# A change to a kernel

A Trainium2 kernel in Tile. Each change is traced through the code before it is run; then its result is given, and at the end why.

## The inputs

From the reference program:

~~~python
D_MODEL = 1024
BATCH = 1
SEQ = 1024
DEPTH = 2
GRID_W = 64
CTX_LEN = 256
W_A = 256
H_A = 4
DH_A = 64
HGRN_CHUNK = 16
W_B = 384
H_B = 4
DH_B = 96
MLSTM_CHUNK = 64
W_C = 384
H_C = 6
DH_C = 64
WIN_ROWS = 8
WIN_COLS = 16
W_MIX = W_A + W_B + W_C
ROPE_BASE = 10000.0
EPS = 1e-6
SPLITS = (('a_q', W_A), ('a_ff', W_A), ('a_fb', W_A), ('a_i', W_A), ('a_z', W_A),
          ('b_q', W_B), ('b_k', W_B), ('b_v', W_B), ('b_o', W_B), ('b_z', W_B), ('b_g', 4 * H_B),
          ('c_q', W_C), ('c_k', W_C), ('c_v', W_C), ('c_z', W_C))
P_IN = 5 * W_A + 5 * W_B + 4 * H_B + 4 * W_C
kernel_name = 'hybrid_hgrn2_mlstm_natten_block'
_drawn_inputs = setup_inputs
def setup_inputs(seed: int = 0) -> dict:
    key = jax.random.key(seed)
    ks = jax.random.split(key, 16)
    nrm = jax.random.normal
    f32 = jnp.float32
    gate_b = jnp.concatenate([0.1 * nrm(ks[12], (DEPTH, 2, H_B), f32),
                              3.0 + 0.5 * nrm(ks[13], (DEPTH, 2, H_B), f32)], axis=1)
    return {
        'x': nrm(ks[0], (BATCH, SEQ, D_MODEL), f32),
        'c': nrm(ks[1], (BATCH, D_MODEL), f32),
        'ctx': nrm(ks[2], (BATCH, CTX_LEN, D_MODEL), f32),
        'c_ctx': nrm(ks[3], (D_MODEL,), f32),
        'w_mod': 0.5 * D_MODEL ** -0.5 * nrm(ks[4], (DEPTH, D_MODEL, 3 * D_MODEL), f32),
        'b_mod': 0.02 * nrm(ks[5], (DEPTH, 3 * D_MODEL), f32),
        'g_pre': 1.0 + 0.02 * nrm(ks[6], (DEPTH, D_MODEL), f32),
        'g_post': 1.0 + 0.02 * nrm(ks[7], (DEPTH, D_MODEL), f32),
        'w_in': D_MODEL ** -0.5 * nrm(ks[8], (DEPTH, D_MODEL, P_IN), f32),
        'w_out': W_MIX ** -0.5 * nrm(ks[9], (DEPTH, W_MIX, D_MODEL), f32),
        'hgrn_lb': 0.5 * nrm(ks[10], (DEPTH, 2, W_A), f32),
        'hgrn_gn': 1.0 + 0.02 * nrm(ks[11], (DEPTH, W_A), f32),
        'mlstm_gate_b': gate_b,
        'mlstm_gn': 1.0 + 0.02 * nrm(ks[14], (DEPTH, W_B), f32),
        'na_rpb': 0.02 * nrm(ks[15], (DEPTH, H_C, 2 * WIN_ROWS - 1, 2 * WIN_COLS - 1), f32),
    }
def setup_inputs(seed=0):
    import zlib
    import numpy as np
    out = dict(_drawn_inputs(seed))
    spreads = {}
    factors = {'g_pre': 3.484,
     'g_post': 6.747,
     'hgrn_lb': 4.275,
     'hgrn_gn': 8.0,
     'mlstm_gn': 8.0,
     'na_rpb': 8.0}
    for name, (base, spread) in spreads.items():
        noise = np.random.default_rng([zlib.crc32(name.encode()), seed]).standard_normal(out[name].shape)
        drawn = base * np.exp(spread * noise) if base else spread * noise
        out[name] = __import__('jax').numpy.asarray(drawn.astype(out[name].dtype))
    for name, factor in factors.items():
        out[name] = (out[name] * factor).astype(out[name].dtype)
    return out
~~~

## The kernel

This version passes the check below. Parts that the changes do not touch are left out, as marked.

~~~python
import math
from itertools import zip_longest
from contextlib import ExitStack, nullcontext
import numpy as np
import concourse.bass as bass
import concourse.tile as tile
from concourse import mybir
F32 = mybir.dt.float32
F32R = mybir.dt.float32r
U8 = mybir.dt.uint8
BF16 = mybir.dt.bfloat16
AF = mybir.ActivationFunctionType
ALU = mybir.AluOpType
PSUM = bass.MemoryType.PSUM
DRAM = bass.MemoryType.DRAM
P = 128
D = 1024
KD = 8
T = 1024
TC = 256
TA = T + TC
PR = 4000
NT = TA // P
NCX = TC // P
LA = 64
NCH = TA // LA
# ... lines 27 to 30 left out
HB, DB = 4, 96
HA, DA = 4, 64
HC, DC = 6, 64
LEVELS = (1, 2, 4, 8, 16, 32)
KC0 = (0, 8, 24, 40)
KCW = (24, 32, 32, 24)
NWIN = 12 * 32
WW = 608
MT = 36
ORDER = ("p0 p1 v q0 p2 f0 f1 p3 q1 f2 f3 G0 G1 e0 G2 c0 d0 G3 e1 G4 c1 d1 e2 G5 c2 d2 G6 G7 W",) * 2
ORDER = ORDER[0] + "".join(f" o{t}" for t in range(10)), ORDER[1] + "".join(f" o{t}" for t in range(2, 10))
PC0 = 50
HG = [sum(1 << 3 * k + g for g in range(3) for k in range(8) if c[g] >> k & 1) for c in ((0, 127, 85), (0, 255, 85))]
PB = 2
S0 = 3
# ... lines 46 to 52 stand in the diff
    with ctx:
        _build(ctx, tc, nc, I, out, dbg, upto)
def _build(ctx, tc, nc, I, out, dbg, upto):
    pool = lambda name, bufs, **k: ctx.enter_context(tc.tile_pool(name=name, bufs=bufs, **k))
    cst = pool("cst", 1)
    sm = pool("sm", 2)
    wp = pool("wp", 7)
    hxp = pool("hxp", 1)
    wk = pool("wk", 1)
    pp = pool("pp", 2, space=PSUM)
    pb = pool("pb", 2, space=PSUM)
    pm = pool("pm", 2, space=PSUM)
    dr = pool("dr", 1, space=DRAM)
    V, A, G, PE = nc.vector, nc.scalar, nc.gpsimd, nc.tensor
    def wt(i, shape, name, dtype=F32):
        return wk.tile(shape, dtype, tag=f"s{i}", name=name)
    def wpt(tag, name, dtype=F32):
        return wp.tile([P, WW], dtype, tag=tag, name=name, bufs={"wh": 7, "wl": 6, "wr": 2}[tag])
    def tqt(name, n=512):
        return sm.tile([P, n], F32, tag="tq", name=name, bufs=3)
    def ahead(n):
        return tc.high_priority(offset=n) if n else nullcontext()
    x1d = dr.tile([TA, D], F32, name="x1d")
    yTd = [dr.tile([D, TA], F32, name=f"yTd{l}") for l in range(2)]
    gTd = [dr.tile([D, TA], F32, name=f"gTd{l}") for l in range(2)]
    ggd = [dr.tile([KD, 2, P], F32, name=f"ggd{l}") for l in range(2)]
    qsd = [dr.tile([2 * P, TA], F32, name=f"qsd{l}") for l in range(2)]
    fsd = [dr.tile([2, HA, P, TA], F32, name=f"fsd{l}") for l in range(2)]
    vsd = [dr.tile([2, P, NT, P], F32, name=f"vsd{l}") for l in range(2)]
    rwd = [dr.tile([8, TA], F32, name=f"rwd{l}") for l in range(2)]
# ... lines 83 to 89 left out
    def load_x(l, t):
        x = wt(XS[l][t], [P, D], f"xi{l}_{t}")
# ... lines 92 to 97 left out
    ones = cst.tile([P, LA], F32, name="ones")
# ... lines 99 to 104 left out
    A.activation(cth, cc, AF.Tanh, scale=0.5)
    V.scalar_tensor_tensor(cc, cth, 1.0, cc, op0=ALU.add, op1=ALU.mult)
    V.tensor_scalar(cc, cc, 0.5, None, op0=ALU.mult)
# ... lines 108 to 115 left out
    lmask = cst.tile([P, len(LEVELS), LA], U8, name="lmask")
# ... lines 117 to 123 left out
    V.memset(lk[:, 0], -math.log(2.0))
# ... lines 125 to 127 left out
    A.activation(sp, sp, AF.Ln, bias=1.0)
    V.scalar_tensor_tensor(sp, dd, 0.0, sp, op0=ALU.min, op1=ALU.subtract)
    V.tensor_tensor(dd, sp, dd, op=ALU.subtract)
    V.tensor_scalar(lk[:, 1], dd, -math.log(2.0), None, op0=ALU.add)
# ... lines 132 to 134 left out
    def constants():
        nc.sync.dma_start(rot0, I["rot0"])
        nc.sync.dma_start(rot1, I["rot1"])
        t = tqt("lmaskf")[:, 0:len(LEVELS) * LA].rearrange("p (l t) -> p l t", t=LA)
# ... lines 139 to 146 left out
    for l in range(2):
        mv.append(cst.tile([P, 2, KD, 2], F32, name=f"mv{l}"))
        gm.append(cst.tile([P, KD, 2], F32, name=f"gm{l}"))
# ... lines 150 to 152 left out
        A.activation(dst, src, AF.Identity, bias=bmod[:, l, j:j + 1], scale=gpp[:, l, s - 1, k:k + 1] if s else 1.0)
    def gate_row(l):
        ps = pm.tile([P, 512], F32, tag="pm", name=f"gmps{l}")
        PE.transpose(ps[0:2 * KD, 0:P], gm[l].rearrange("p k w -> p (k w)"), ident)
        gr = sm.tile([2 * KD, P], F32, tag="On", name=f"gr{l}", bufs=1)
        V.tensor_copy(gr, ps[0:2 * KD, 0:P])
        nc.sync.dma_start(ggd[l].rearrange("k w c -> (k w) c"), gr)
    def silu_row(dst, th):
        A.activation(th, dst, AF.Tanh, scale=0.5)
        V.scalar_tensor_tensor(dst, th, 1.0, dst, op0=ALU.add, op1=ALU.mult)
        V.tensor_scalar(dst, dst, 0.5, None, op0=ALU.mult)
    def dots(dst, w, rows, junk):
        for i, r in enumerate(rows):
# ... lines 166 to 172 left out
            rows = sm.tile([P, 2, RQ], F32, tag="tg", name=f"crows{i0}", bufs=1)
# ... lines 174 to 191 left out
    pace = [0.0, math.inf]
    def spare(n):
        for _ in range(n):
# ... lines 195 to 202 left out
    def norm(l, t, x):
        if l == 0:
            junk = pb.tile([P, D], F32, tag="pb", name=f"xj{l}_{t}") if t < 6 else wt(10, [P, D], f"xj{l}_{t}")
# ... lines 206 to 208 left out
    class Hx:
        def __init__(self, l, xns):
            self.l, self.xns, self.parts = l, xns, {}
        def tiles(self, k):
            if k not in self.parts:
                self.parts[k] = [hxp.tile([P, TA], F32R, tag=f"h{c}{k}", name=f"h{c}{self.l}_{k}") for c in "hl"]
# ... lines 215 to 217 left out
        def transposes(self, k, t0, n, ps=None):
            if ps is None:
                nm = f"hxps{self.l}_{t0}_{k}"
                ps = pb.tile([P, D], F32, tag="pb", name=nm) if n > 4 or k % 2 else pm.tile([P, 512], F32, tag="pm", name=nm)
# ... lines 222 to 224 left out
        def spread(self, k, t0, n, ps=None):
# ... lines 226 to 230 left out
            sc, sh = mv[l][:, 1, k, w:w + 1], mv[l][:, 0, k, w:w + 1]
            for c0 in range(0, n * P, 512):
                N = min(512, n * P - c0)
                s = slice(t0 * P + c0, t0 * P + c0 + N)
                nm = f"hf{l}_{t0}_{c0}_{k}"
                if t0 == 0:
                    fu = tqt(nm)
                elif k % 2:
                    fu = wk.tile([P, 5, P], F32, tag=f"h{k // 2 % 2}", name=nm).rearrange("p a b -> p (a b)")
                else:
                    fu = sm.tile([P, NWIN + TC], F32, tag="RB", name=nm)
                A.activation(fu[:, :N], ps[:, c0:c0 + N], AF.Identity, scale=sc, bias=sh)
                V.tensor_copy(hh[:, s], fu[:, :N])
                (G if HG[l] >> k * 3 + TG.index((t0, n)) & 1 else V).tensor_tensor(hl[:, s], fu[:, :N], hh[:, s].bitcast(F32), op=ALU.subtract)
        def spreads(self, k):
            nm = f"hxps{self.l}_0_{k}"
            if k % 2:
                ps = pb.tile([P, D], F32, tag="pb", name=nm)
                pss = [ps[:, 0:512], ps[:, 512:D]]
            else:
                pss = [pm.tile([P, 512], F32, tag="pm", name=f"{nm}_{i}") for i in range(2)]
            for g, ps in zip(TG, pss):
                self.transposes(k, *g, ps)
            for g, ps in zip(TG, pss):
                self.spread(k, *g, ps)
    ev = [EV]
    clk = [0.0]
    def mm(out, lhsT, rhs, start=True, stop=True):
        n = math.prod(rhs.shape[1:])
# ... lines 260 to 267 left out
    def split(raw, wh, wl, eng=None):
        A.activation(wh, raw, AF.Copy)
        (eng or G).tensor_tensor(wl, raw, wh.bitcast(F32), op=ALU.subtract)
    pre = {}
    def load_w(slab, per, n, name, first=False):
        ws = []
        for i in range(KD // per):
            wl = wpt("wl", f"wl{name}_{i}", F32R)
            wh = wpt("wh", f"wh{name}_{i}", F32R)
            raw = (sm.tile([P, NWIN + TC], F32, tag="RB", name=f"wr{name}_{i}") if first and i > 1
                   else wpt("wr", f"wr{name}_{i}"))
            nc.sync.dma_start(raw[:, :per * n], slab[:, i * per * n:(i + 1) * per * n])
            split(raw[:, :per * n], wh[:, :per * n], wl[:, :per * n])
            for j in range(per):
                ws.append((wh[:, j * n:(j + 1) * n], wl[:, j * n:(j + 1) * n]))
# ... lines 283 to 285 left out
        ps = pp.tile([P, 512], F32, tag="pp", name=f"pp{name}_{t0}")
# ... lines 287 to 294 left out
    def proj_cm(hx, slab, groups, evac, name, m=P):
        ws = load_w(slab, 4, m, name)
        for (t0, N) in groups:
            ps = yield from cm_group(hx, ws, t0, N, m, name)
            with ahead(ev[0]):
                evac(t0, N, ps)
    def proj_tm(hx, slab, n, tiles, evac, name, lead=None, side=iter(())):
# ... lines 302 to 310 left out
        if lead:
# ... lines 312 to 317 left out
            for ps, t, _, _ in two:
                with ahead(ev[0]):
                    evac(t, ps)
        for a in tiles:
            if lead and a[0] in (2, 3):
                if a[0] == 2:
                    ps2 = pb.tile([P, 1024], F32, tag="pb", name=f"pp{name}_2")
# ... lines 325 to 333 left out
            with ahead(ev[0]):
# ... lines 335 to 337 left out
    def gate_unit(l, j, hx):
# ... lines 339 to 341 left out
        for t0, N in (LATG if l == 1 else ALLG):
            z = tqt(f"gz{l}_{j}_{t0}")
            if wo:
                ps = yield from cm_group(hx, wo, t0, N, P, f"Go{l}_{j}")
                with ahead(ev[0]):
                    A.activation(z[:, :N], ps[:, :N], AF.Tanh, scale=0.5)
            ps = yield from cm_group(hx, wz, t0, N, P, f"Gz{l}_{j}")
            with ahead(ev[0]):
# ... lines 350 to 358 left out
    S, done, at = {}, set(), {}
    def lockstep(gens, width):
        todo, ready = list(gens), {}
        while todo or ready:
            while todo and len(ready) < width:
                ready[todo.pop(0)] = clk[0]
            g = min(ready, key=ready.get)
            if ready[g] > clk[0]:
                yield ready[g] - clk[0]
            lag = next(g, None)
            if lag is None:
                del ready[g]
            else:
                ready[g] = clk[0] + lag
    late = []
    def flushing(gen):
        for lag in gen:
            while late and clk[0] >= late[0][0]:
                late.pop(0)[1]()
            yield lag
# ... lines 379 to 406 left out
                    "W": lambda: out_weights(l), "o": lambda: out_tile(l, i)}[k]()
# ... lines 408 to 426 left out
    def mlstm_gates(l):
# ... lines 428 to 431 left out
        for t0, n in TG:
            ps = pm.tile([P, 512], F32, tag="pm", name=f"gct{l}_{t0}")
# ... lines 434 to 446 left out
        A.activation(t1, t1, AF.Ln, bias=1.0)
        lf = fg
        V.scalar_tensor_tensor(lf, fg, 0.0, t1, op0=ALU.min, op1=ALU.subtract)
        f, w = slice(0, 4), slice(32, 36)
        V.tensor_tensor_scan(b, rst, lf, 0.0, op0=ALU.mult, op1=ALU.add)
        V.tensor_tensor_scan(b[w][:, ::-1], rst[w][:, ::-1], lf[w][:, ::-1], 0.0, op0=ALU.mult, op1=ALU.add)
        V.tensor_tensor_scan(m, lf, ig, 0.0, op0=ALU.add, op1=ALU.max)
# ... lines 454 to 456 left out
        bL, mE, mP, aC, dM = [sm.tile([MT, NT], F32, tag=n_, name=f"{n_}{l}", bufs=1) for n_ in ("bL", "mE", "mP", "aC", "dM")]
# ... lines 458 to 466 left out
        V.tensor_tensor(dM, bL, mE, op=ALU.subtract)
        V.tensor_tensor(aC, dM, mP, op=ALU.add)
        A.activation(aC, aC, AF.Exp)
        g = ig
        V.tensor_tensor(g, ig, b, op=ALU.subtract)
        V.tensor_tensor(b, b, m, op=ALU.subtract)
        E = t1
        G.tensor_tensor(v3(E), v3(b), mP[:, :, None].to_broadcast([MT, NT, P]), op=ALU.add)
        A.activation(E, E, AF.Exp)
# ... lines 476 to 478 left out
        A.activation(m, m, AF.Exp, scale=-1.0)
# ... lines 480 to 483 left out
        yield WAIT["gate"]
        cols = []
        for i, rr in enumerate((g, EW, m, E)):
            ps = pm.tile([P, 512], F32, tag="pm", name=f"gcp{l}_{i}")
# ... lines 488 to 493 left out
            cols.append(cl)
# ... lines 495 to 497 left out
    def mlstm_proj(l, h, hx):
# ... lines 499 to 501 left out
        if h == 0:
            GC = S["gc"] = wt((12, 10)[l], [P, NT, P], f"GC{l}")
# ... lines 504 to 508 left out
        Q = wt(par, [P, NT, DB], f"Q{l}_{h}")
        K = wt(par + 1, [P, NT, DB], f"K{l}_{h}")
        Vx = wt(par + 2, [P, NT, DB + 2], f"Vx{l}_{h}")
# ... lines 512 to 520 left out
        yield from proj_tm(hx, I["wB"][l, h - 1] if h else I["wB0"][l], n, [(t, DB if t < y0 else 0, n) for t in range(NT)], evac, f"B{l}_{h}", lead, side)
        S["p", h] = Q, K, Vx
    def lead0(hx):
        xs, ws = hx.xns, []
        def load(b):
            for q in range(4):
                ws.append(hxp.tile([P, D], F32, tag=f"h{'hl'[q % 2]}{2 * b + q // 2}", name=f"wm0_{b}_{q}"))
            for q in (2, 0, 3, 1):
                nc.sync.dma_start(ws[4 * b + q], I["w_first"][b, q])
        def mod_row(b):
            n = D // 4
            ps = pm.tile([P, 512], F32, tag="pm", name=f"modr{b}")
# ... lines 533 to 535 left out
            with ahead(ev[0]):
                A.activation(row[0:2, 0:n], ps[0:2, 0:n], AF.Copy)
            return row
        def mods(b, row):
            ps = pm.tile([P, 512], F32, tag="pm", name=f"modt{b}")
            for i in range(2):
                tr(ps[:, 2 * i:2 * i + 2], row[0:2, i * P:(i + 1) * P])
            with ahead(ev[0]):
                for i in range(2):
                    mod_done(0, KD + 2 * b + i, ps[:, 2 * i:2 * i + 2])
            for i in range(2):
                acc = sm.tile([P, 2], F32, tag="acc", name=f"acc{b}_{i}", bufs=4)
                dots(acc, ws[4 * b + 2 + i], rows, wt(10, [P, D], f"dj{b}_{i}"))
                mod_done(0, 2 * b + i, acc)
        load(0)
# ... lines 551 to 555 left out
        load(1)
        rows = []
        for w in range(2):
            cb = wt(10, [P, KD, P], f"cb{w}")
            V.tensor_copy(cb, cc[:, :, w:w + 1].to_broadcast([P, KD, P]))
            ps = pb.tile([P, D], F32, tag="pb", name=f"crow{w}")
            for i in range(KD):
                mm(ps[:, i * P:(i + 1) * P], cb[:, i, :], ident)
            r = wt((0, 2)[w], [P, D], f"crow{w}")
            A.activation(r, ps, AF.Copy)
            rows.append(r)
# ... lines 567 to 571 left out
        for b in range(2, 4):
            load(b)
        for b in range(4):
            for g, pool_, w in ((TG[0], pm, 256), (TG[1], pb, 512)):
                ps = pool_.tile([P, 2 * w], F32, tag=pool_.name, name=f"hxps0_{g[0]}_{b}")
                pss = [hx.transposes(2 * b + i, *g, ps[:, w * i:w * i + w]) for i in range(2)]
                for i in range(2):
                    hx.spread(2 * b + i, *g, pss[i])
# ... lines 580 to 592 left out
    def lead1(hx):
# ... lines 594 to 596 left out
        yield from range(KD)
    def mlstm_rotary(l, h):
        Q, K, _ = S["p", h]
        for j, X in enumerate((K, Q)):
            TM = wt(11, [P, 8, DB], f"TM{l}_{h}_{j}")
            vx = lambda a: a.rearrange("p t (x s f) -> p t x s f", x=2, s=2)
            sv, tv = vx(X[:, NCX:]), vx(TM)
# ... lines 604 to 610 left out
    def mlstm_decay(l, h):
# ... lines 612 to 614 left out
        for d in range(2):
            sg = 1 if d == 0 else -1
            w = wt((6, 12)[d], [P, NT, P], f"RB{l}_{h}_{d}")
            wv = w[:, y0:]
            nc.sync.dma_start(wv.rearrange("p c t -> p (c t)"), rwd[l][HB * d + h, y0 * P:].unsqueeze(0).to_broadcast([P, TA - y0 * P]))
# ... lines 620 to 622 left out
            D.append(w)
    def mlstm_head(l, h):
# ... lines 625 to 628 left out
        (_, ewcol, emcol, ecol), ab = S["g"]
        if ("rot", h) not in S:
# ... lines 631 to 633 left out
        D = S["D", h]
        qT = wt(7, [DB, TA], f"qT{l}_{h}")
        kT = wt(8, [DB, TA], f"kT{l}_{h}")
        for t0, n in TG:
            if t0 < y0:
                continue
            for X, dst, sc in ((Q, qT, DB ** -0.5), (K, kT, 1.0)):
                ps = pm.tile([P, 512], F32, tag="pm", name=f"qkT{l}_{h}_{t0}_{sc == 1.0}")
                for t in range(t0, t0 + n):
                    tr(ps[0:DB, (t - t0) * P:(t - t0 + 1) * P], X[:, t, :])
                A.activation(dst[:, t0 * P:(t0 + n) * P], ps[0:DB, :n * P], AF.Copy, scale=sc)
            yield WAIT["qkT"]
        Cs = [wt(9 + i, [DB, NT // 2, 2, DB + 2], f"Cs{l}_{h}_{i}") for i in range(2)]
# ... lines 647 to 650 left out
        nxt = dict(zip(ORDB, ORDB[1:]))
        for c in range(NT):
            vw = wk.tile([P, 2, DB + 2], F32, tag=f"h{c % 2}", name=f"vw{l}_{h}_{c}")
            V.tensor_tensor(vw[:, :, 0:W1], Vx[:, c, None, 0:W1].to_broadcast([P, 2, W1]),
                            ewcol[:, c, :, h:h + 1].to_broadcast([P, 2, W1]), op=ALU.mult)
            ps = pm.tile([P, 512], F32, tag="pm", name=f"ups{l}_{h}_{c}")
# ... lines 657 to 666 left out
        for c, nx in zip(ORDB[1:], ORDB[2:]):
            V.scalar_tensor_tensor(C(nx, 1), C(c, 1), ab[0:DB, HB + h, c:c + 1], C(nx, 1), op0=ALU.mult, op1=ALU.add)
        for t0, n in TG:
            if t0 < y0:
                continue
            ps = pm.tile([P, 512], F32, tag="pm", name=f"st{l}_{h}_{t0}")
# ... lines 673 to 679 left out
        def rotate_next():
            if h + 1 < HB and f"p{h + 1}" in done and ("rot", h + 1) not in S:
                S["rot", h + 1] = True
                mlstm_rotary(l, h + 1)
        rotate_next()
        if h == HB - 1:
            for u in ("q0", "f0"):
                yield u
            hgrn_load(l, 0)
        H = wt(par, [P, NT, DB], f"H{l}_{h}")
        ssq = sm.tile([P, NT], F32, tag="ssq", name=f"ssq{l}_{h}")
        def store(t0, c1):
            n = (c1 - t0) * P
            ps = pm.tile([P, 512], F32, tag="pm", name=f"yBp{l}_{h}_{t0}")
            for t in range(t0, c1):
                tr(ps[0:DB, (t - t0) * P:(t - t0 + 1) * P], H[:, t, :])
            yT = tqt(f"yB{l}_{h}_{t0}")[0:DB, 0:n]
            A.activation(yT, ps[0:DB, 0:n], AF.Copy)
            nc.sync.dma_start(yTd[l][256 + h * DB:256 + (h + 1) * DB, t0 * P:c1 * P], yT)
            if c1 == NT:
                done.add(f"b{h}")
        for c0 in range(y0, NT, 2):
            ps = pb.tile([P, 1024], F32, tag="pb", name=f"ov{l}_{h}_{c0}")
            o = ps.rearrange("p (c x d v) -> p c x d v", c=2, x=2, d=2)[:, :, :, :, 0:W1]
            nu = sm.tile([P, 2, 2, DB + 2], F32, tag="RB", name=f"nu{l}_{h}_{c0}")
# ... lines 705 to 725 left out
            if c1 in (2, 6, 10):
                late.append((clk[0] + WAIT["yB"], lambda t0=max(c1 - 4, 0), c1=c1: store(t0, c1)))
            rotate_next()
            yield WAIT["ov"]
        if h + 1 < HB:
            mlstm_decay(l, h + 1)
            if ("rot", h + 1) not in S:
                yield f"p{h + 1}"
                rotate_next()
                yield WAIT["rot"]
    def hgrn_v(l, hx):
        def evac_v(t, ps):
            v = tqt(f"av{l}_{t}")
            A.activation(v[:, 0:256], ps[:, 0:256], AF.Copy)
            nc.sync.dma_start(vsd[l].rearrange("i p t c -> p t i c")[:, t], v[:, 0:256].rearrange("p (i c) -> p i c", i=2))
        yield from proj_tm(hx, I["wA"][l], 256, [(t, 0, 256) for t in range(NT)], evac_v, f"Av{l}")
    def hgrn_q(l, p, hx):
# ... lines 743 to 745 left out
            V.scalar_tensor_tensor(tz[:, :N], tz[:, :N], 1.0, ps[:, :N], op0=ALU.add, op1=ALU.mult)
            nc.sync.dma_start(qsd[l][p * P:(p + 1) * P, t0:t0 + N], tz[:, :N])
        yield from proj_cm(hx, I["wcm"][l, 4 + p], LATG if l == 1 else ALLG, evac_q, f"Aq{l}_{p}")
    def hgrn_f(l, h, hx):
        nm = f"{l}_{h}"
        def evac_f(t0, N, ps):
            s = slice(t0, t0 + N)
            th, e = [tqt(f"{n_}{nm}_{t0}") for n_ in ("ft", "fe")]
            A.activation(th[:, :N], ps[:, :N], AF.Tanh, scale=0.5)
            A.activation(e[:, :N], th[:, :N], AF.Abs)
            A.activation(ps[:, :N], ps[:, :N], AF.Relu)
            A.activation(ps[:, :N], ps[:, :N], AF.Exp, scale=-1.0, bias=lk[:, l, h:h + 1])
            V.scalar_tensor_tensor(e[:, :N], e[:, :N], 1.0, ps[:, :N], op0=ALU.add, op1=ALU.mult)
            V.tensor_scalar(th[:, :N], th[:, :N], fa[:, l, h:h + 1], fb[:, l, h:h + 1], op0=ALU.mult, op1=ALU.add)
# ... lines 760 to 770 stand in the diff
            G.memset(KQ[w, 0:tok0], 0.0)
            G.memset(QK[f, 0:tok0], 0.0)
        nc.sync.dma_start(KQ[f], fsd[l][0, h, 0:64])
        nc.sync.dma_start(QK[w], fsd[l][0, h, 64:128])
        nc.sync.dma_start(KQ[w, tok0:], q)
        nc.sync.dma_start(QK[f, tok0:], q)
        nc.sync.dma_start(FG, fsd[l][1, h])
    def hgrn_head(l, h):
        last = l == 1
        y0 = NCX if last else 0
        tok0 = y0 * P
        f, w = slice(0, 64), slice(64, 128)
# ... lines 783 to 794 stand in the diff
                cs = slice((2 * t + e) * LA, (2 * t + e + 1) * LA)
                o = 512 * d + (t - y0) * LA // 2
                mm(ps[64 * e:64 * e + 64, o:o + LA // 2].rearrange("p (n m) -> p n m", m=m), (KQ, QK)[d][(f, w)[d], cs],
                   (QK, KQ)[d][(f, w)[d], cs].rearrange("p (n s m) -> p n s m", s=2, m=m)[:, :, 1 - d, :])
            for d in range(2):
# ... lines 800 to 814 stand in the diff
            ta, tb = [vw(FG, s_)[:, :, 0:1] for s_ in range(2)]
            for X, s_, d in ((KQ, 0, tb), (QK, 1, ta)):
                x = vw(X, s_)
                V.tensor_tensor(x, x, d.to_broadcast([P, TA // (2 * m), m]), op=ALU.mult)
            V.tensor_tensor(ta, ta, tb, op=ALU.mult)
            yield WAIT["gr"]
# ... lines 821 to 827 stand in the diff
                for ps, X, r in zip(pss, (KQ, QK), (f, w)):
                    tr(ps[:, t * LA:(t + 1) * LA], X[r, (t0 + t) * P:(t0 + t + 1) * P], r)
            for ps, r in zip(pss, (f, w)):
# ... lines 831 to 837 stand in the diff
        orders = (list(range(NCH)), [3, 2, 1, 0] + list(range(NCH - 1, 3, -1)))
        for t0, n in ((0, 2), (2, 8)):
            ups = {}
            if not t0:
                while clk[0] < at.get("upc", 0.0):
                    yield at["upc"] - clk[0]
                at["upc"] = clk[0] + WAIT["upc"]
            if t0:
                ps = pb.tile([P, 1024], F32, tag="pb", name=f"up{nm}_{t0}")
                banks = [ps[:, 0:512], ps[:, 512:1024]]
            else:
                banks = [pm.tile([P, 512], F32, tag="pm", name=f"up{nm}_{t0}_{e}") for e in range(2)]
            for t in range(n):
                for e in range(2):
                    r = slice(64 * e, 64 * e + 64)
                    ups[2 * (t0 + t) + e] = u = banks[e][:, t * LA:(t + 1) * LA]
                    mm(u, kt[r, t0 + t, :], Vt[r, t0 + t, hs])
            for j in range(2 * t0, min(2 * (t0 + n), NCH - 1)):
                for r, o in ((f, orders[0]), (w, orders[1])):
                    c, nx = o[j], o[j + 1]
                    if j == 0:
                        V.tensor_copy(Sx[r, nx, :], ups[c][r])
                    else:
                        V.scalar_tensor_tensor(Sx[r, nx, :], Sx[r, c, :], dec[r, c:c + 1], ups[c][r], op0=ALU.mult, op1=ALU.add)
            yield WAIT["up"] if t0 else WAIT["upc"]
# ... lines 863 to 869 stand in the diff
                continue
            ps = pm.tile([P, 512], F32, tag="pm", name=f"op{nm}_{t0}")
            for part in range(2):
                if part and t0:
                    yield WAIT["st"]
                for t in range(t0, t0 + n):
                    for e in range(2):
                        c = 2 * t + e
                        es = slice(64 * e, 64 * e + 64)
                        o = ps[es, (t - t0) * 64:(t - t0 + 1) * 64]
                        if part:
                            mm(o, QK[:, c * LA:(c + 1) * LA], Sx[:, c, :], False, t == t0 + n - 1)
# ... lines 882 to 888 stand in the diff
        n = NT - y0
        SQ = wt((11, 3)[p], [P, NT, P], f"SQA{l}_{p}")
        G.tensor_tensor(SQ[:, y0:], O2[:, y0:], O2[:, y0:], op=ALU.mult)
        ssq = sm.tile([P, 2 * NT], F32, tag="ssqA", name=f"ssqA{l}_{p}")
        V.tensor_reduce(ssq[:, 2 * y0:], SQ[:, y0:].rearrange("p t (h v) -> p (t h) v", v=64), axis=mybir.AxisListType.X, op=ALU.add)
        r = rstd_of(ssq[:, 2 * y0:], 2 * n, 1.0 / DA, 256.0 * EPS, f"A{l}_{p}")
        O2v = O2[:, y0:].rearrange("p t (h v) -> p (t h) v", v=64)
        V.tensor_tensor(O2v, O2v, r[:, :, None].to_broadcast([P, 2 * n, 64]), op=ALU.mult)
        yT = wt((11, 3)[p], [P, TA], f"yTA{l}_{p}")
        yield WAIT["yA"]
        for t0, nn in TG:
            if t0 < y0:
                continue
            ps = pm.tile([P, 512], F32, tag="pm", name=f"yAp{l}_{p}_{t0}")
            for t in range(t0, t0 + nn):
                tr(ps[:, (t - t0) * P:(t - t0 + 1) * P], O2[:, t, :])
            A.activation(yT[:, t0 * P:(t0 + nn) * P], ps[:, :nn * P], AF.Copy)
        nc.sync.dma_start(yTd[l][p * P:(p + 1) * P, tok0:], yT[:, tok0:])
        done.add(f"A{p}")
    CWID = sum(KCW)
    CO = [TC + 8 * sum(KCW[:i]) for i in range(4)]
    VS = ((1, 2, 11, 12),) * 3
    HS = [slice(64 * i, 64 * i + 64) for i in range(2)]
    def natten_k(l, p, hx):
        kh, kl = [wt((0, 8)[i], [P, TA], f"ck{l}_{p}_{i}", F32R) for i in range(2)]
        def evk(t0, N, ps):
            s = slice(t0, t0 + N)
            A.activation(kh[:, s], ps[:, :N], AF.Copy, scale=DC ** -0.5)
            V.scalar_tensor_tensor(kl[:, s], ps[:, :N], DC ** -0.5, kh[:, s].bitcast(F32), op0=ALU.mult, op1=ALU.subtract)
        yield from proj_cm(hx, I["wcm"][l, 6 + 3 * p + 1], ALLG, evk, f"Ck{l}_{p}")
        S["k", p] = kh, kl
    def natten_v(l, p, hx):
        cv = S["cv", p] = [wt((4, 5)[i], [P, TC + 8 * CWID], f"cv{l}_{p}_{i}") for i in range(2)]
        def evv(t0, N, ps):
# ... lines 923 to 926 left out
            for cb, w in enumerate(KCW):
                dst = cv[t0 // 768][:, CO[cb]:CO[cb] + 8 * w].rearrange("p (r c) -> p r c", c=w)
                (V.tensor_copy if cb % 2 else lambda o_, i_: A.activation(o_, i_, AF.Copy))(dst, src[:, :, KC0[cb]:KC0[cb] + w])
        yield from proj_cm(hx, I["wcm"][l, 6 + 3 * p + 2], ALLG, evv, f"Cv{l}_{p}")
    def natten_q(l, p, hx):
        qs = [wt((6, 7)[i], [P, TA], f"cq{l}_{p}_{i}", F32R) for i in range(2)]
        def evq(t0, N, ps):
# ... lines 934 to 942 left out
            done.add(f"d{p}_{(t0 - TC) // 512 if t0 else None}")
        S["q", p] = qs
        yield from proj_cm(hx, I["wcm"][l, 6 + 3 * p + 0], LATG if l == 1 else ALLG, evq, f"Cq{l}_{p}")
    def natten_vt(l, p):
        cv = S["cv", p]
        VTt = S["vt", p] = [wt(i, [P, 5, 2, 2, DC], f"VT{l}_{p}_{i}", F32R) for i in VS[p]]
        for i, cbs in ((0, None), (0, (0, 3)), (0, (1, 2)), (1, (0, 3)), (1, (1, 2))):
            ps = pm.tile([P, 512], F32, tag="pm", name=f"vtp{l}_{p}_{i}_{cbs}")
            w = 4 * KCW[cbs[0]] if cbs else P
            o = [CO[cb] + m * w for cb in cbs for m in range(2)] if cbs else [0, P]
            if i and cbs[0] == 0:
                yield WAIT["vtp"]
            for m, o_ in enumerate(o):
# ... lines 956 to 964 left out
        done.add(f"vt{p}")
    def natten_pair(l, p):
        last = l == 1
        (kh, kl), (qh, ql), VTt = S["k", p], S["q", p], S["vt", p]
        lat = lambda a: a[:, TC:].rearrange("p (r c) -> p r c", c=GRID)
        yCs = {}
        if p == 2:
            S["yC"] = wt(4, [P, TA], f"yC{l}")
        dst = yTd[l][640 + p * P:640 + (p + 1) * P]
        win = lambda cb, rg: VTt[2 * (rg // 2) + (cb in (1, 2))][:, 2 * (cb >= 2) + rg % 2]
        class Block:
            def __init__(self, rb, cb):
                self.rb, self.cb, self.nm = rb, cb, f"{l}_{p}_{rb}_{cb}"
                q0 = cb * P if rb is None else TC + 512 * rb + P * cb
                self.q = slice(q0, q0 + P)
                self.w = 0 if rb is None else KCW[cb]
                self.nk, self.wk4 = 12 * self.w, 4 * self.w
            def scores(self):
                nm, nk, rb, cb = self.nm, self.nk, self.rb, self.cb
                self.S2, bias, self.ps = [], [], []
                ps = self.ps
                for i in range(2):
                    self.S2.append(wk.tile([P, 5 * P], F32, tag=f"h{i}", name=f"S2{nm}_{i}"))
                    bias.append(sm.tile([P, NWIN + TC], F32, tag="RB", name=f"bias{nm}_{i}") if nk else None)
                    if nk:
                        nc.sync.dma_start(bias[i][:, 0:nk + TC], I["rpb"][l, 2 * p + i, 3 * rb + (0, 1, 1, 2)[cb], :, 0:nk + TC])
                    ps.append(pb.tile([P, 1024], F32, tag="pb", name=f"sc{nm}_{i}"))
                for a, k, st, sp in ((qh, kh, True, False), (qh, kl, False, False), (ql, kh, False, True)):
                    for i, hs in enumerate(HS):
                        mm(ps[i][:, 512:512 + TC], a[hs, self.q], k[hs, 0:TC], st, sp)
                    for i, hs in enumerate(HS if nk else ()):
                        mm(ps[i][:, 512 - nk:512], a[hs, self.q], lat(k)[hs, 4 * rb:4 * rb + 12, KC0[cb]:KC0[cb] + self.w], st, sp)
                nmx = sm.tile([P, 2], F32, tag="nmx", name="nmx" + nm, bufs=4)
                den = sm.tile([P, 2], F32, tag="den", name="den" + nm, bufs=4)
                for i, S2 in enumerate(self.S2):
# ... lines 1000 to 1010 left out
            def context(self):
                ps = pm.tile([P, 512], F32, tag="pm", name="tc" + self.nm)
                self.Pc = wt(3, [P, 4, 2, P], "Pc" + self.nm, F32R)
# ... lines 1014 to 1017 left out
            def window(self, i):
                if not self.nk:
                    return
                ps = pm.tile([P, 512], F32, tag="pm", name=f"tw{self.nm}_{i}")
                self.Pw.append(wt((10, 9)[i], [P, 3, 2, P], f"Pw{self.nm}_{i}", F32R))
# ... lines 1023 to 1025 left out
            def values(self, nxt):
# ... lines 1027 to 1029 left out
                else:
                    pv = pm.tile([P, 512], F32, tag="pm", name="pv" + self.nm)
                    pvs = [pv[:, 0:256], pv[:, 256:512]]
                n = 5 if nk else 2
                for i in range(2):
                    tiles = [(P, self.Pc[:, 2 * i + j], VTt[j][:, 4]) for j in range(2)]
                    tiles += [(wk4, self.Pw[i][:, j], win(cb, rb + j)) for j in range(3 if nk else 0)]
                    for m, (r, pt, vt) in enumerate(tiles):
                        mm(pvs[i], vt[0:r, i].rearrange("p i d -> p (i d)"),
                           pt[0:r].rearrange("p i q -> p (i q)"), m == 0, m == n - 1)
                o = sm.tile([64, 2, P], F32, tag="On", name="o" + self.nm, bufs=1)
# ... lines 1041 to 1045 left out
                elif cb == 0:
                    yCs[rb] = wpt("wh", f"yTC{self.nm}")
# ... lines 1048 to 1052 left out
                for i, hs in enumerate(HS):
# ... lines 1054 to 1059 left out
                if cb == (1 if rb is None else 3):
                    if p < 2 or dbg:
                        nc.sync.dma_start(dst[:, t0:t0 + n], yC[:, c0:c0 + n])
                    if p == 2:
                        done.add(f"y{rb}")
                        at[f"y{rb}"] = clk[0] + WAIT["y"]
        blocks = [] if last else [Block(None, i) for i in range(NCX)]
        blocks += [Block(rb, cb) for rb in range(2) for cb in range(4)]
        for b, nxt in zip([None] + blocks, blocks + [None]):
            if b:
                b.context()
                b.window(0)
                yield WAIT["t"]
# ... lines 1073 to 1075 left out
            if nxt is blocks[-1]:
                done.add(f"s{p}")
            if b:
                b.window(1)
                yield WAIT["pt"]
                b.values(nxt)
            if nxt:
                yield WAIT["sc"] if b else WAIT["sc0"]
        done.add(f"n{p}")
    def out_weights(l):
        wq = S["w"] = [hxp.tile([P, TA], F32R, tag=f"h{'hl'[i % 2]}{i // 2}", name=f"ow{l}_{i}") for i in range(13)]
# ... lines 1087 to 1091 left out
        for s in range(2):
            for k in range(KD):
# ... lines 1094 to 1097 left out
                for c in range(0, 512, n):
                    pick = lambda rs: next(t[:, o + c - c0:o + c - c0 + n] for (t, o, m), c0 in zip(rs, (0, rs[0][2])) if c0 <= c < c0 + m)
# ... lines 1100 to 1106 left out
        for w in range(2 if l == 0 else 1):
            if w:
                g = [sm.tile([P, 512], F32, tag="tg", name=f"gg{l}_{w}_0", bufs=1), wpt("wh", f"gg{l}_{w}_1")[:, 0:512]]
# ... lines 1110 to 1113 left out
            S["gg"].append(g)
        at["W"] = clk[0] + WAIT["W"]
        return
        yield
    def out_prep(l, t):
# ... lines 1119 to 1121 left out
        yl = hxp.tile([P, KD, P], F32R, tag="hl7", name=f"yl{l}_{t}") if t % 2 else wt(5, [P, KD, P], f"yl{l}_{t}", F32R)
        for s in range(2):
            gr = wpt("wl", f"ygr{l}_{t}_{s}")[:, 0:512].rearrange("p (k t) -> p k t", t=P)
            yr = wpt("wr", f"yr{l}_{t}_{s}")[:, 0:512].rearrange("p (k t) -> p k t", t=P)
            n = 4 - s
            nc.sync.dma_start(gr, kp(gTd[l])[:, 4 * s:4 * s + 4, ts_])
            nc.sync.dma_start(yr[:, 0:n], kp(yTd[l])[:, 4 * s:4 * s + n, ts_])
            V.tensor_tensor(gr[:, 0:n], gr[:, 0:n], yr[:, 0:n], op=ALU.mult)
            h, w = yh[:, 4 * s:4 * s + n], yl[:, 4 * s:4 * s + n]
            A.activation(h, gr[:, 0:n], AF.Copy)
            G.tensor_tensor(w, gr[:, 0:n], h.bitcast(F32), op=ALU.subtract)
        if l == 0 and "n2" in done:
            xo = wt(XS[1][t], [P, D], f"xo{l}_{t}")
# ... lines 1135 to 1140 left out
        S["o", t] = yh, yl, gr, xs, xo
        at[f"t{t}"] = clk[0] + WAIT["prep"]
        done.add(f"t{t}")
    def out_tile(l, t):
        y0 = NCX if l == 1 else 0
        blk = f"y{None if t < NCX else (t - NCX) // 4}"
        yield "W"
        yield f"t{t}"
        yh, yl, gr, xs, xo = S["o", t]
        while l == 0 and "n2" in done and reload:
# ... lines 1151 to 1155 left out
        ps = [pp.tile([P, 512], F32, tag="pp", name=f"u{l}_{t}_{s}") for s in range(2)] if t == y0 else [None] * 2
        if lead:
            u = pb.tile([P, 1024], F32, tag="pb", name=f"u{l}_{t}")
            ps = [u[:, 0:512], u[:, 512:1024]]
        def mms(s, k, part):
            a, i = ((yh, 0), (yh, 1), (yl, 0))[part]
            c0 = 0
            for w, o, n in S["runs"](k, i, s):
                mm(ps[s][:, c0:c0 + n], a[:, k], w[:, o:o + n], st[s], sp[s] == 3 * KD - 1)
                c0 += n
            st[s] = False
            sp[s] += 1
        st, sp = [True, True], [0, 0]
        def fin():
            V.tensor_tensor(gr[:, 3], gr[:, 3], S["yC"][:, t * P:(t + 1) * P], op=ALU.mult)
            A.activation(yh[:, 7], gr[:, 3], AF.Copy)
            V.tensor_tensor(yl[:, 7], gr[:, 3], yh[:, 7].bitcast(F32), op=ALU.subtract)
# ... lines 1173 to 1180 left out
        if t == y0:
            at["f"] = clk[0] + 1.0
            done.add("f")
            yield "f"
        if lead:
            pre["B1_0"] = load_w(I["wB0"][1], 2, 3 * DB + 4 * HB, "B1_0", True)
            for k in range(KD):
                for s in range(2):
                    for part in range(3):
                        mms(s, k, part)
                    if s:
                        while 2 * len(nhx.parts) + 1 < 8 * (k + 1) // 5 and len(nhx.parts) < KD - 2:
# ... lines 1193 to 1196 left out
        for s in range(2):
# ... lines 1198 to 1211 left out
            with ahead(ev[0]):
# ... lines 1213 to 1225 left out
        if l == 0:
            V.tensor_tensor(ssx[:, t:t + 1], s2[:, 0:1], s2[:, 1:2], op=ALU.add)
            if xo is None:
                reload.append(t)
            else:
                nhx.xns[t] = xo
                norm(1, t, xo)
    nhx, reload = Hx(1, [None] * NT), []
    for l in range(2):
        hx = nhx if l else Hx(0, [])
        at.clear()
        S.clear()
        done.clear()
        pace[:] = [6.0, clk[0] + PC0 if l == 0 else math.inf]
        def mixers():
            yield "p0"
# ... lines 1242 to 1258 stand in the diff
            for p in range(3):
                yield f"e{p}"
                if p == 0:
                    yield from hgrn_norm(l, 1)
                yield from natten_vt(l, p)
                yield f"c{p}"
                if p == 2 and l == 0:
                    spare(1000)
                    gate_row(0)
                    gate_row(1)
                if p == 2:
                    done.add("gg")
                yield from natten_pair(l, p)
        with tc.manual_schedule(engines={mybir.EngineType.PE}):
            drive(mixers(), ORDER[l].split())
        if dbg and l == 0:
# ... lines 1275 to 1277 left out
            dbg("yT", yTd[0])
# ... lines 1279 to 1281 left out
def layout(inputs):
# ... lines 1283 to 1307 left out
    wk = w.reshape(2, KD, P, cur)
    def pick(cols):
        return np.ascontiguousarray(wk[:, :, :, cols].transpose(0, 2, 1, 3))
# ... lines 1311 to 1333 left out
    for rb in range(2):
        for ty, cb in enumerate((0, 1, 3)):
# ... lines 1336 to 1350 left out
    for pos in (t // GRID, t % GRID):
        ang = pos.astype(np.float32)[:, None] * inv[None, :]
        tab.append(np.stack([np.cos(ang), np.sin(ang)]).astype(np.float32))
    o["rot0"] = np.ascontiguousarray(tab[0].reshape(2, 8, P, 24).transpose(2, 0, 1, 3))
    o["rot1"] = np.ascontiguousarray(tab[1].reshape(2, 8, P, 24)[:, 0].transpose(1, 0, 2))
    s_, t_ = (ar(P) % LA)[:, None], ar(LA)[None, :]
    lm = np.stack([(s_ // (2 * m) == t_ // (2 * m)) & (s_ // m != t_ // m) for m in LEVELS], axis=1).astype(np.float32)
    o["lmask"] = lm
    rb_ = np.ones((MT, TA), np.float32)
# ... lines 1360 to 1363 left out
def kernel(**inputs):
    import concourse.bacc as bacc
    from concourse.bass_utils import run_bass_kernel_spmd
# ... lines 1367 to 1374 left out
~~~

## The check

Each version is built for the chip and then run in the instruction-level simulator with its race detector on. The run must end, and the outputs must be finite and agree with the reference within bounds. A version can fail by a data race, a semaphore race, a deadlock, NaN or inf, wrong values, a read of memory that it has not written, or a refusal by the build. The simulator fills memory that was never written with NaN and refuses most reads of bytes that still belong to an earlier tile. Tile gives a tile its slot at its first write; tiles of one tag take their slots in the order in which the code first writes them, while other ready work may be reordered; a deadlock over slots is found when the kernel is built.

## Change 1, to the kernel above

~~~diff
--- before.py
+++ after.py
@@ -46,7 +46,7 @@
 SE = 2
 EV = 3500
 NEED = {"p2": ("b0",), "p3": ("b1",), "e0": ("A0",), "c0": ("o1",), "d0": ("o1",), "G4": ("o1",), "e1": ("vt0",), "c1": ("s0",), "d1": ("s0",), "e2": ("vt1",), "c2": ("s1",), "d2": ("s1",), "G7": ("s1",), "W": ("c2", "d2", "e2", "G7", "gg")} | {f"o{t}": ("W",) for t in range(10)}
-WAIT = {"gate": 28.0, "rot": 14.0, "qkT": 0.8, "ov": 1.4, "yB": 9.0, "load": 8.0, "gr": 4.0, "ktp": 1.5, "up": 8.0, "upc": 3.0, "yA": 9.0, "vtp": 0.5, "sc": 1.2, "sc0": 3.0, "t": 0.3, "pt": 1.2, "W": 8.0, "prep": 8.0, "st": 6.0, "y": 2.0}
+WAIT = {"gate": 28.0, "rot": 14.0, "qkT": 0.8, "ov": 1.4, "yB": 9.0, "load": 8.0, "gr": 4.0, "ktp": 1.5, "up": 8.0, "upc": 3.0, "yA": 9.0, "vtp": 0.5, "sc": 1.2, "sc0": 3.0, "t": 0.3, "pt": 1.2, "W": 8.0, "prep": 8.0, "gd": 4.0, "st": 6.0, "y": 2.0}
 def build(tc, I, out, dbg=None, upto="all"):
     nc = tc.nc
     ctx = ExitStack()
@@ -760,11 +760,11 @@
             nc.sync.dma_start(fsd[l][0, h, :, s], e[:, :N])
             nc.sync.dma_start(fsd[l][1, h, :, s], th[:, :N])
         yield from proj_cm(hx, I["wcm"][l, h], ALLG, evac_f, f"Af{nm}")
+    HSL = ((0, 1, 2), (6, 7, 8), (9, 12, 10), (6, 7, 8))
     def hgrn_load(l, h):
         tok0 = TC if l == 1 else 0
-        i = h % 2
         nm = f"{l}_{h}"
-        KQ, QK, FG = S["A", h] = [wt(6 * i + j, [P, TA], f"{n_}{nm}") for j, n_ in enumerate(("KQ", "QK", "FG"))]
+        KQ, QK, FG = S["A", h] = [wt(HSL[h][j], [P, TA], f"{n_}{nm}") for j, n_ in enumerate(("KQ", "QK", "FG"))]
         f, w = slice(0, 64), slice(64, 128)
         q = qsd[l][h * 64:(h + 1) * 64, tok0:]
         if tok0:
@@ -783,12 +783,11 @@
         nm = f"{l}_{h}"
         p, i = divmod(h, 2)
         hs = slice(64 * i, 64 * i + 64)
+        if p:
+            while not all(u in done for u in (f"q{p}", f"f{h}")) or i and f"x{h - 2}" not in done:
+                yield 1.0
+            hgrn_load(l, h)
         KQ, QK, FG = S["A", h]
-        AT = wk.tile([P, NT, LA], F32, tag=f"h{i}", name=f"AT{nm}")
-        if i == 0:
-            vt = wt((4, 3)[p], [P, NT, P], f"Vt{l}_{p}")
-            nc.sync.dma_start(vt, vsd[l][p])
-            S["V", p] = [vt]
         def gram(m, li):
             ps = pb.tile([P, 1024], F32, tag="pb", name=f"gr{nm}_{li}")
             for t, e, d in ((t, e, d ^ e) for t in range(y0, NT) for d in range(2) for e in range(2)):
@@ -800,15 +799,25 @@
                 v4 = lambda a: a.rearrange("p t (n s m) -> p t n s m", s=2, m=m)[:, :, :, 1 - d, :]
                 src = ps[:, 512 * d:512 * d + (NT - y0) * LA // 2].rearrange("p (t n m) -> p t n m", n=LA // (2 * m), m=m)
                 V.copy_predicated(v4(AT[:, y0:, :]), v4(lmask[:, li:li + 1, :].to_broadcast([P, NT - y0, LA])), src)
-        E = wt(((9, 12), (9, 10))[p][i], [P, TA], f"E{nm}")
+        if p:
+            yield WAIT["load"]
+        E = wt((3, 11, 3, 0)[h], [P, TA], f"E{nm}")
         V.tensor_tensor(E[:, tok0:], KQ[:, tok0:], QK[:, tok0:], op=ALU.mult)
+        for X, r in ((QK, f), (KQ, w)):
+            V.tensor_tensor(X[r, tok0:], X[r, tok0:], FG[r, tok0:], op=ALU.mult)
+        yield WAIT["gd"]
+        while p and f"x{h - 2}" not in done:
+            yield 1.0
+        AT = wk.tile([P, NT, LA], F32, tag=f"h{i}", name=f"AT{nm}")
         ps = pb.tile([P, 1024], F32, tag="pb", name=f"gd{nm}")
         for t in range(y0, NT):
             mm(ps[:, (t - y0) * LA:(t - y0 + 1) * LA], E[:, t * P:(t + 1) * P], ones)
         A.activation(AT[:, y0:, :], ps[:, 0:(NT - y0) * LA].rearrange("p (c t) -> p c t", t=LA), AF.Copy)
-        for X, r in ((QK, f), (KQ, w)):
-            V.tensor_tensor(X[r, tok0:], X[r, tok0:], FG[r, tok0:], op=ALU.mult)
-        yield WAIT["gr"]
+        if i == 0:
+            vt = wt((4, 3)[p], [P, NT, P], f"Vt{l}_{p}")
+            nc.sync.dma_start(vt, vsd[l][p])
+            S["V", p] = [vt]
+        yield 1.0
         for li, m in enumerate(LEVELS):
             gram(m, li)
             vw = lambda a, s_: a.rearrange("p (n s m) -> p n s m", s=2, m=m)[:, :, s_, :]
@@ -821,7 +830,7 @@
         done.add(f"g{h}")
         dec = sm.tile([P, NCH], F32, tag="dec", name=f"dec{nm}")
         V.tensor_copy(dec, FG[:, ::LA])
-        kt = wt(6 * i + 2, [P, NT, P], f"Kt{nm}")
+        kt = wt(HSL[h][2], [P, NT, P], f"Kt{nm}")
         for t0, n in ((0, 2), (2, 8)):
             pss = [pm.tile([P, 512], F32, tag="pm", name=f"ktp{nm}_{t0}_{d}") for d in range(2)]
             for t in range(n):
@@ -831,7 +840,7 @@
                 A.activation(kt[:, t0:t0 + n, r], ps[:, 0:n * LA].rearrange("p (t c) -> p t c", c=LA), AF.Copy)
             yield WAIT["ktp"]
         A.activation(QK[w, tok0:], KQ[w, tok0:], AF.Copy)
-        Sx = wt(6 * i, [P, NCH, LA], f"S{nm}")
+        Sx = wt(HSL[h][0], [P, NCH, LA], f"S{nm}")
         G.memset(Sx[f, 0, :], 0.0)
         G.memset(Sx[w, 3, :], 0.0)
         Vt = S["V", p][0]
@@ -863,7 +872,7 @@
         while f"g{h ^ 1}" not in done:
             yield 1.0
         if len(S["V", p]) == 1:
-            S["V", p].append(wt((5, 10)[p], [P, NT, P], f"O2{l}_{p}"))
+            S["V", p].append(wt((5, 1)[p], [P, NT, P], f"O2{l}_{p}"))
         Vt, O2 = S["V", p]
         for t0, n in ((0, 2), (2, 8)):
             if t0 < y0:
@@ -882,7 +891,10 @@
                         else:
                             mm(o, AT[es, t, :], Vt[es, t, hs], t == t0, False)
             A.activation(O2[:, t0:t0 + n, hs], ps[:, :n * 64].rearrange("p (t v) -> p t v", v=64), AF.Copy)
+        done.add(f"x{h}")
     def hgrn_norm(l, p):
+        while any(f"x{2 * p + i}" not in done for i in range(2)):
+            yield 1.0
         y0 = NCX if l == 1 else 0
         tok0 = y0 * P
         O2 = S["V", p][1]
@@ -1242,17 +1254,13 @@
             yield from mlstm_gates(l)
             for h in range(HB):
                 yield from flushing(mlstm_head(l, h))
-            for p in range(2):
-                for u in ("v", f"q{p}", f"f{2 * p}", f"f{2 * p + 1}"):
-                    yield u
-                if p:
-                    hgrn_load(l, 2)
-                hgrn_load(l, 2 * p + 1)
-                if not p:
-                    yield WAIT["load"]
-                pace[1] = math.inf
-                ev[0] = PR + 300
-                yield from flushing(lockstep([hgrn_norm(l, 0)] * p + [hgrn_head(l, 2 * p), hgrn_head(l, 2 * p + 1)], 2 + p))
+            for u in ("v", "q0", "f0", "f1"):
+                yield u
+            hgrn_load(l, 1)
+            yield WAIT["load"]
+            pace[1] = math.inf
+            ev[0] = PR + 300
+            yield from flushing(lockstep([hgrn_head(l, 0), hgrn_head(l, 1), hgrn_head(l, 2), hgrn_norm(l, 0), hgrn_head(l, 3)], 3))
             ev[0] = EV
             done.add("o1")
             pace[:] = 4.0, clk[0]
~~~

### Trace

1. The diff, in order.
 - `WAIT` gains `"gd": 4.0`.
 - `HSL` gives SBUF tags for KQ/QK/FG: head 0 s0,s1,s2; head 1 s6,s7,s8; head 2 s9,s12,s10; head 3 s6,s7,s8.
 - `hgrn_head`: heads 2 and 3 poll for q/f (and x1 for head 3), then load themselves. E moves to s3, s11, s3, s0. The FG products come before `gd`. AT (h0/h1) and Vt (s4/s3) come later.
 - Kt and Sx follow `HSL`; O2 of pair 1 moves from s10 to s1.
 - `x{h}` is added at a head's end; `hgrn_norm` polls it.
 - One lockstep of width 3 runs head 0, head 1, head 2, norm 0, head 3.

2. E0 takes s3. Can it meet the H of the last mLSTM head, if that is also in s3? The `par` line is left out; s0–s2 are loaded before H is written, so s3 is plausible. The last `store` is due 9.0 after its block. `WAIT["ov"]` plus `WAIT["load"]` pass 9.4, then the lockstep writes E0. Heads 0 and 1 reach `yield WAIT["gd"]` with no PE work, head 2 polls or loads, and the lockstep yields outwards. `flushing` then emits the store transposes, before any `gd` matmul. On the hand-ordered PE, E0 waits on transposes that precede its readers. Closed by that order.

3. Slots of head 2. s9, s12 and s10 last held Cs, RB or GC, all emitted by then. E2 (s3) is written 8.0 or more after head 2 starts; head 0's `gd` is emitted at 4.0, and `min(ready, key=ready.get)` puts it first. Vt1 (s3) follows the `gd` that reads E2. Clean.

4. Slots of head 3. It enters only when two generators have ended. Head 2 cannot end before `g3`, and norm 0 needs x0 and x1, so heads 0 and 1 have ended. s6–s8 and s0 (Sx0) have no later reader. O2 of pair 1 in s1 (was QK0) needs g2 and g3, hence later still. Norm 1 emits its O2 reads before `natten_vt` writes s1. AT2 and AT3 wait on `while p and f"x{h - 2}" not in done`. No fault.

5. Does polling starve? q1, f2, f3 stand before e0 in `ORDER`, and only e0 needs A0. `drive` is left out, but a numeric yield is its existing protocol.

6. PSUM tag `pm` has two buffers. Which tiles stay live across a yield? In the output loop, `ps = pm.tile(... name=f"op{nm}_{t0}")` gets its slot from part 0, then `if part and t0: yield WAIT["st"]` keeps it for 6.0 until part 1 is emitted on the PE, which runs in written order. Two other places need both buffers at once: `pss = [pm.tile(...) for d in range(2)]` with transposes alternating between them, and `banks = [pm.tile(...) for e in range(2)]` for up at t0=0.
 If one of these is emitted inside another head's 6.0, its second tile needs a slot. The first tile still has later transposes or readers, and the held op tile needs PE work that stands later on the same queue. That is a cycle.

7. Does the earlier spacing avoid it for heads 0 and 1? After `g0`, head 0 spends 1.5+1.5+3.0+8.0 = 14 before output. Head 1 trails by a few units and its last `pm` pair (up at t0=0) is 3 after `g1`. With a trail near 3 that is at 6, well before 14. Heads 0 and 1 may then hold both buffers together, but head 2 is stopped before any PSUM use until x0. Safe.

8. Heads 2 and 3. How far does head 3 trail now? Head 2 has loaded and multiplied ahead, so its `gd` comes at most about 1.0 after x0. Head 3 starts at x1, then `WAIT["load"]` 8.0 and `WAIT["gd"]` 4.0. `at["upc"]` makes head 1 trail head 0 by at least 3.0, so x1 is about x0+3. The lag is about 12+3−1 = 14 or more. Should f2 be late instead, the lag is f3−f2 or more: 24 matmuls over 1280 columns, about 12.8 µs at one column per cycle at 2.4 GHz.

9. Run it from g2 = 0. Head 2: kt at 0 and 1.5, up at 3 and 6, output from 14 plus PE time (about 17). Then it meets `while f"g{h ^ 1}" not in done: yield 1.0`.
 - Lag 16 or more past head 2's arrival: `g3` is set and in the same step kt at t0=0 is emitted. Head 2's poll falls within 1.0, before head 3's 1.5 ends. It emits op at t0=0, then part 0 of op at t0=2, and sleeps 6.0. Head 3 next emits kt at t0=2 with two `pm` tiles: one buffer is held, so the cycle of step 6 closes.
 - Lag 14 to 16: kt may precede the hold, but up at t0=0 falls 3 plus PE time after `g3`, at 18 to 20, while the hold runs from about 17 to 23. Same cycle with `banks`.
 - A lag under about 12 would escape.
 For layer 1 the op at t0=0 is skipped but t0=2 still holds, so the same applies.

10. The old code ran heads 2 and 3 from one instant, with both loads before the lockstep, so their trail stayed small. Removing that joint start removes the spacing that kept `pm` pairs out of the 6.0 window.

11. Remaining: tag `dec` (two buffers): dec2 is written after x0 and a full gram phase, when dec0 and dec1 are both read out. Norm 0's `pm` tiles come about 9 after x1, while heads 2 and 3 are in grams on `pb`. No new operand forms or engines appear.

12. Weighing. SBUF slots and flags all close. The trail of about 14 between heads 2 and 3 against the op tile's hold is the fault: PE order plus two `pm` buffers yields a cycle over slots, which the build would find. The exact clock depends on unprinted `mm` and `drive` lines, which leaves some room for escape. Forecast: deadlock at build.

Verdict before the run: it deadlocks (chance of passing: 35 in 100).

### Result

The version deadlocked.

~~~text
DeadlockException: Deadlock detected!
Tile crows768_7599 (needed by I-7600, InstDMACopy from kernel.py::175) is waiting for a slot of tag 'tg' of pool 'sm' (bufs=1); all of that tag's slots are held by crows512_4032.
Tile bias0_0_0_1_0_7551 (needed by I-7552, InstDMACopy from kernel.py::1002) is waiting for a slot of tag 'RB' of pool 'sm' (bufs=2); all of that tag's slots are held by bias0_0_0_0_0_7453, bias0_0_0_0_1_7457.
Tile S0_3_6848 (needed by I-6849, InstMemset from kernel.py::844) is waiting for a slot of tag 's6' of pool 'wk' (bufs=1); all of that tag's slots are held by KQ0_3_5905.
Tile whCq0_0_0_7279 (needed by I-7282, InstActivation from kernel.py::269) is waiting for a slot of tag 'wh' of pool 'wp' (bufs=7); all of that tag's slots are held by whCk0_0_0_7101, whCk0_0_1_7107, whGo0_3_0_6700, whGo0_3_1_6706, whGz0_3_0_6712, whGz0_3_1_6718, wm1_12_512_7179.
Tile wm1_10_512_7146 (needed by I-7147, InstDMACopy from kernel.py::181) is waiting for a slot of tag 'wl' of pool 'wp' (bufs=6); all of that tag's slots are held by wlCk0_0_0_7100, wlCk0_0_1_7106, wlGo0_3_0_6699, wlGo0_3_1_6705, wlGz0_3_0_6711, wlGz0_3_1_6717.
Tile wrCv0_1_0_7536 (needed by I-7537, InstDMACopy from kernel.py::279) is waiting for a slot of tag 'wr' of pool 'wp' (bufs=2); all of that tag's slots are held by wrCq0_0_0_7280, wrCq0_0_1_7286.
Tile ktp0_3_2_1_6809 (needed by I-6811, InstMatmult from kernel.py::267) is waiting for a slot of tag 'pm' of pool 'pm' (bufs=2); all of that tag's slots are held by ktp0_3_2_0_6808, op0_2_2_6791.
If the tiles on a line above must be live at the same time, raise bufs= for their tag or give some of them another tag.
  line 1379, in kernel: with tile.TileContext(nc, schedule_with_timeline_sim=True) as tc:
~~~

## Trying a fix

Steps 6 and 9 found it: `ktp0_3_2_1` waits for `pm` (bufs=2), held by its partner `ktp0_3_2_0` and by `op0_2_2`, paused between its parts. The repair must pause before the op tile's first write; another PSUM buffer is unavailable with all eight banks assigned.

~~~diff
--- before.py
+++ after.py
@@ -878,8 +878,8 @@
             if t0 < y0:
                 continue
+            if t0:
+                yield WAIT["st"]
             ps = pm.tile([P, 512], F32, tag="pm", name=f"op{nm}_{t0}")
             for part in range(2):
-                if part and t0:
-                    yield WAIT["st"]
                 for t in range(t0, t0 + n):
                     for e in range(2):
~~~

Both parts and the evacuation of an op tile now follow each other with no yield between them, so no other head can place a `pm` pair inside its lifetime, in either layer and at any lag. Matmul order within the accumulation group is unchanged, and no tile is added. The shifted PE interleaving could expose a second cycle over SBUF slots, likely around the reused s3 or the unprinted `drive` lines, but the flags traced above close those uses. Chance of passing: 80 in 100.

The patched version passed the check.

The patched version passed, so the cause holds; it was not run on a chip. The patch cures the fault and keeps every part of the change. It gives up emitting part 0 before the 6.0 pause at t0=2. "The repair must pause before the op tile's first write" is too strong: filling and evacuating one `ktp` tile before the next would need one free buffer. The first `up` tiles would too, if each were copied to SBUF before the next is filled, because the loop that updates `Sx` reads both tiles in turn. The second was not run.

## Why change 1 failed

The rule comes from the code and the message: PE is under `manual_schedule`, so its order is the written one, and a tile held across a yield keeps one of the two `pm` buffers while any other generator may emit. A place that needs both buffers then waits for work behind itself.

The passing kernel had the same hold, but it loaded heads 2 and 3 before one lockstep and started them together. That joint start, not a flag, kept the pairs out of the hold.

On a chip. The build stops while the instructions are being ordered, so no program exists and nothing reaches a chip.

The trace in hindsight. Steps 6, 8 and 9 decided it: the output tile held over 6.0, the late head 3 and the paired `ktp` tiles. The message matches step 9's first branch in layer 0; the `up` branch did not show in a run.

Step 11 is false in "while heads 2 and 3 are in grams": head 3 still has 8.0 + 4.0 = 12 to wait after x1, so at 9 after x1 it is before its `gd`. It uses no `pm` tile then either, so nothing changes.

The lag of about 14 rested on the left-out `mm` and `drive` lines. The result settles that head 3 came late enough to meet the hold, not the size of the lag, and layer 1 was not shown to deadlock. The patched version passes without depending on that lag, and it touches none of the tiles on the message's other lines, so those waits needed no repair of their own.

To carry over. When a change shifts the start of one generator against another on a hand-ordered PE, list each PSUM tile held across a yield and each place that interleaves writes to two tiles of the same tag, and count the buffers when the two meet.
